# Rework of how the Gated DeltaNet 16×16 diagonal blocks move between the chunk layout and the solve layout, with per-group expansion and hand-over to the tensor engine

A Trainium2 kernel in raw Bass, reviewed for correctness before it was run.

## The reference

~~~python
import jax, jax.numpy as jnp
from jax import lax
import numpy as np
D_MODEL = 1024
BATCH = 1
SEQ = 1024
DEPTH = 1
N_META = 16
CHUNK = 64
HG_HEADS = 4
HG_DK = 128
HG_DV = 128
GDN_HEADS = 4
GDN_DK = 128
GDN_DV = 128
CONV_W = 4
HG_WIDTH = HG_HEADS * HG_DK
GDN_WIDTH = GDN_HEADS * GDN_DV
D_MIX = HG_WIDTH + GDN_WIDTH
IN_COLS = 4 * HG_WIDTH + 4 * GDN_WIDTH + 2 * GDN_HEADS
EPS = 1e-6
kernel_name = "hymba_hgrn2_gated_deltanet_layer"
def rmsnorm(x, w):
    xf = x.astype(jnp.float32)
    y = xf * lax.rsqrt(jnp.mean(xf * xf, axis=-1, keepdims=True) + EPS)
    return (y * w.astype(jnp.float32)).astype(x.dtype)
def gated_rmsnorm(o, z, w):
    of = jnp.transpose(o, (0, 2, 1, 3)).astype(jnp.float32)
    y = of * lax.rsqrt(jnp.mean(of * of, axis=-1, keepdims=True) + EPS) * w.astype(jnp.float32)
    B, T = y.shape[0], y.shape[1]
    return (y.reshape(B, T, -1) * jax.nn.silu(z.astype(jnp.float32))).astype(z.dtype)
def heads(a, H):
    B, T, _ = a.shape
    return jnp.transpose(a.reshape(B, T, H, -1), (0, 2, 1, 3))
def causal_conv(x, w):
    C = x.shape[-1]
    return lax.conv_general_dilated(x, w[:, None, :].astype(x.dtype), window_strides=(1,),
                                    padding=((CONV_W - 1, 0),),
                                    dimension_numbers=('NWC', 'WIO', 'NWC'),
                                    feature_group_count=C)
def to_chunks(a, C):
    B, H, T = a.shape[:3]
    return jnp.moveaxis(a.reshape((B, H, T // C, C) + a.shape[3:]), 2, 0)
def from_chunks(o):
    nc, B, H, C, d = o.shape
    return jnp.moveaxis(o, 0, 2).reshape(B, H, nc * C, d)
def run_chunked(step, inputs, S0, C):
    xs = tuple(to_chunks(a, C) for a in inputs)
    S, o = lax.scan(step, S0, xs)
    return S, from_chunks(o)
def causal_mixer(step, inputs, S0):
    meta = tuple(a[:, :, :N_META] for a in inputs)
    real = tuple(a[:, :, N_META:] for a in inputs)
    S, o_meta = run_chunked(step, meta, S0, N_META)
    _, o_real = run_chunked(step, real, S, CHUNK)
    return jnp.concatenate([o_meta, o_real], axis=2)
def hgrn2_chunk(S, inp):
    q, k, v, logf = inp
    C = q.shape[2]
    G = jnp.cumsum(logf, axis=2)
    causal = jnp.tril(jnp.ones((C, C), dtype=bool))
    diff = G[:, :, :, None, :] - G[:, :, None, :, :]
    decay = jnp.exp(jnp.where(causal[None, None, :, :, None], diff, -jnp.inf))
    A = jnp.einsum('bhtd,bhtsd,bhsd->bhts', q, decay, k)
    o = jnp.einsum('bhts,bhsv->bhtv', A, v) + jnp.einsum('bhtd,bhdv->bhtv', q * jnp.exp(G), S)
    G_last = G[:, :, -1]
    S_new = jnp.exp(G_last)[..., None] * S + jnp.einsum(
        'bhsd,bhsv->bhdv', k * jnp.exp(G_last[:, :, None, :] - G), v)
    return S_new, o
def gdn_chunk(S, inp):
    q, k, v, g, beta = inp
    C = q.shape[2]
    dv = v.shape[-1]
    gam = jnp.cumsum(g, axis=-1)
    diff = gam[..., :, None] - gam[..., None, :]
    strict = jnp.tril(jnp.ones((C, C), dtype=bool), -1)
    incl = jnp.tril(jnp.ones((C, C), dtype=bool))
    dec_strict = jnp.exp(jnp.where(strict, diff, -jnp.inf))
    dec_incl = jnp.exp(jnp.where(incl, diff, -jnp.inf))
    A = beta[..., None] * jnp.einsum('bhtd,bhsd->bhts', k, k) * dec_strict
    lhs = jnp.eye(C, dtype=A.dtype) + A
    rhs = jnp.concatenate([beta[..., None] * v, (beta * jnp.exp(gam))[..., None] * k], axis=-1)
    sol = lax.linalg.triangular_solve(lhs, rhs, left_side=True, lower=True)
    U, W = sol[..., :dv], sol[..., dv:]
    u = U - jnp.einsum('bhtd,bhdv->bhtv', W, S)
    qk = jnp.einsum('bhtd,bhsd->bhts', q, k) * dec_incl
    o = jnp.einsum('bhtd,bhdv->bhtv', q * jnp.exp(gam)[..., None], S) + jnp.einsum('bhts,bhsv->bhtv', qk, u)
    g_last = gam[..., -1]
    S_new = jnp.exp(g_last)[..., None, None] * S + jnp.einsum(
        'bhsd,bhsv->bhdv', k * jnp.exp(g_last[..., None] - gam)[..., None], u)
    return S_new, o
def hybrid_layer(h, norm_w, w_in, conv_w, lower_bound, hg_norm_w, gdn_A_log, gdn_dt_bias, gdn_norm_w, w_out):
    B, T, _ = h.shape
    f32 = jnp.float32
    u = rmsnorm(h, norm_w)
    proj = jnp.einsum('btd,dc->btc', u, w_in)
    cuts = np.cumsum([HG_WIDTH, HG_WIDTH, HG_WIDTH, HG_WIDTH, 3 * GDN_WIDTH, GDN_WIDTH, GDN_HEADS])
    hg_q, hg_f, hg_i, hg_z, gd_qkv, gd_z, gd_a, gd_b = jnp.split(proj, [int(c) for c in cuts], axis=-1)
    q = heads(jax.nn.silu(hg_q.astype(f32)), HG_HEADS)
    lb = lower_bound.astype(f32)
    f = lb + (1.0 - lb) * jax.nn.sigmoid(hg_f.astype(f32))
    k = heads(1.0 - f, HG_HEADS)
    logf = heads(jnp.log(f), HG_HEADS)
    v = heads(hg_i.astype(f32), HG_HEADS)
    S0 = jnp.zeros((B, HG_HEADS, HG_DK, HG_DV), f32)
    o_hg = causal_mixer(hgrn2_chunk, (q, k, v, logf), S0)
    y_hg = gated_rmsnorm(o_hg, hg_z, hg_norm_w)
    qkv = jax.nn.silu(causal_conv(gd_qkv, conv_w).astype(f32))
    gq, gk, gv = jnp.split(qkv, 3, axis=-1)
    gq = heads(gq, GDN_HEADS)
    gk = heads(gk, GDN_HEADS)
    gv = heads(gv, GDN_HEADS)
    gq = gq * lax.rsqrt(jnp.sum(gq * gq, -1, keepdims=True) + EPS) * (GDN_DK ** -0.5)
    gk = gk * lax.rsqrt(jnp.sum(gk * gk, -1, keepdims=True) + EPS)
    g = -jnp.exp(gdn_A_log.astype(f32)) * jax.nn.softplus(gd_a.astype(f32) + gdn_dt_bias.astype(f32))
    g = jnp.transpose(g, (0, 2, 1))
    beta = jnp.transpose(jax.nn.sigmoid(gd_b.astype(f32)), (0, 2, 1))
    S0g = jnp.zeros((B, GDN_HEADS, GDN_DK, GDN_DV), f32)
    o_gd = causal_mixer(gdn_chunk, (gq, gk, gv, g, beta), S0g)
    y_gd = gated_rmsnorm(o_gd, gd_z, gdn_norm_w)
    y = jnp.concatenate([y_hg, y_gd], axis=-1)
    return jnp.einsum('btc,cd->btd', y, w_out).astype(h.dtype)
def setup_inputs(seed: int = 0) -> dict:
    key = jax.random.key(seed)
    ks = jax.random.split(key, 14)
    f32 = jnp.float32
    x = jax.random.normal(ks[0], (BATCH, SEQ, D_MODEL), f32)
    meta_tokens = jax.random.normal(ks[1], (N_META, D_MODEL), f32)
    norm_w = 1.0 + 0.02 * jax.random.normal(ks[2], (DEPTH, D_MODEL), f32)
    w_in = jax.random.normal(ks[3], (DEPTH, D_MODEL, IN_COLS), f32) * D_MODEL ** -0.5
    conv_w = jax.random.normal(ks[4], (DEPTH, CONV_W, 3 * GDN_WIDTH), f32) * CONV_W ** -0.5
    hg_lb_logits = 0.5 * jax.random.normal(ks[5], (DEPTH + 1, HG_WIDTH), f32)
    hg_norm_w = 1.0 + 0.02 * jax.random.normal(ks[6], (DEPTH, HG_DV), f32)
    gdn_A_log = jnp.log(jax.random.uniform(ks[7], (DEPTH, GDN_HEADS), f32, 1.0, 16.0))
    dt = jnp.exp(jax.random.uniform(ks[8], (DEPTH, GDN_HEADS), f32, jnp.log(0.001), jnp.log(0.1)))
    gdn_dt_bias = dt + jnp.log(-jnp.expm1(-dt))
    gdn_norm_w = 1.0 + 0.02 * jax.random.normal(ks[9], (DEPTH, GDN_DV), f32)
    w_out = jax.random.normal(ks[10], (DEPTH, D_MIX, D_MODEL), f32) * D_MIX ** -0.5
    final_norm_w = 1.0 + 0.02 * jax.random.normal(ks[11], (D_MODEL,), f32)
    return {"x": x, "meta_tokens": meta_tokens, "norm_w": norm_w, "w_in": w_in, "conv_w": conv_w,
            "hg_lb_logits": hg_lb_logits, "hg_norm_w": hg_norm_w, "gdn_A_log": gdn_A_log,
            "gdn_dt_bias": gdn_dt_bias, "gdn_norm_w": gdn_norm_w, "w_out": w_out,
            "final_norm_w": final_norm_w}
def reference(x, meta_tokens, norm_w, w_in, conv_w, hg_lb_logits, hg_norm_w, gdn_A_log,
              gdn_dt_bias, gdn_norm_w, w_out, final_norm_w):
    B = x.shape[0]
    meta = jnp.broadcast_to(meta_tokens[None].astype(x.dtype), (B, N_META, D_MODEL))
    h = jnp.concatenate([meta, x], axis=1)
    lower_bounds = jnp.cumsum(jax.nn.softmax(hg_lb_logits.astype(jnp.float32), axis=0), axis=0)
    for l in range(DEPTH):
        h = h + hybrid_layer(h, norm_w[l], w_in[l], conv_w[l], lower_bounds[l], hg_norm_w[l],
                             gdn_A_log[l], gdn_dt_bias[l], gdn_norm_w[l], w_out[l])
    y = rmsnorm(h, final_norm_w)
    return y[:, N_META:]
_drawn_inputs = setup_inputs
def setup_inputs(seed=0):
    import zlib
    import numpy as np
    out = dict(_drawn_inputs(seed))
    spreads = {}
    factors = {'norm_w': 3.43, 'hg_norm_w': 7.387, 'gdn_norm_w': 7.229, 'final_norm_w': 2.829}
    for name, (base, spread) in spreads.items():
        noise = np.random.default_rng([zlib.crc32(name.encode()), seed]).standard_normal(out[name].shape)
        drawn = base * np.exp(spread * noise) if base else spread * noise
        out[name] = __import__('jax').numpy.asarray(drawn.astype(out[name].dtype))
    for name, factor in factors.items():
        out[name] = (out[name] * factor).astype(out[name].dtype)
    return out
~~~

## The kernel before

This version passed the check below.

Parts that the change does not touch are left out, as marked.

~~~python
from contextlib import ExitStack
import concourse.bass as bass
from concourse import mybir
F32 = mybir.dt.float32
F32R = mybir.dt.float32r
U8 = mybir.dt.uint8
ALU = mybir.AluOpType
ACT = mybir.ActivationFunctionType
P = 128
D = 1024
KT = D // P
HEADS = 4
META = 16
SEQ = 1024
NC = 1 + SEQ // P
NT = NC * P
PAD = P - META
TOK = NT - PAD
NG = 3
GC = NC // NG
GW = GC * P
LEVELS = 7
WIDTH = HEADS * P
GD_COLS = 4 * WIDTH
AB_COLS = 8 * WIDTH
EPS = 1e-6
PIECES = ((0, 352), (352, 352), (704, 336))
PARTS = KT
RING = 6
CONVW = 4
OUT_K = KT - 2
TILES = SEQ // P
GD_KINDS = (1, 2, 0, 3)
BASE = 4
BLK = 1 << BASE
BLKS = P // BLK
ROWS = BLKS * NC
def live(g):
    return range(1 if g == 0 else 0, GC)
def first(g):
    return live(g)[0] * P
class Bank:
    def __init__(self, names, ring=RING):
        self.at = {n: (i % ring, i // ring) for i, n in enumerate(names)}
def hybrid_layer(nc, x, meta_tokens, norm_w, w_in, conv_w, lb_logits, hg_norm_w, A_log, dt_bias,
# ... lines 46 to 48 left out
    def sb(name, shape, dt=F32, stack=ctx):
        used[name] = used.get(name, 0) + 1
        name += f"_{used[name]}" if used[name] > 1 else ""
        return stack.enter_context(nc.sbuf_tensor(name, shape, dt))
    gam_dram = nc.dram_tensor("gamma_scratch", [HEADS * NC, P], F32, kind="Internal").ap()
    y_dram = nc.dram_tensor("y_scratch", [OUT_K, P, NT], F32, kind="Internal").ap()
# ... lines 55 to 62 left out
    raw = [sb(f"w_raw{i}", [P, KT, P]) for i in range(2)]
    wh = [sb(f"w_high{i}", [P, KT, P], F32R) for i in range(2)]
    wl = [sb(f"w_low{i}", [P, KT, P], F32R) for i in range(2)]
    hq, hth, hv, hz = (sb(n, [P, NT]) for n in ("hg_q", "hg_th", "hg_v", "hg_z"))
    xq, xk, xv = (sb(n, [P, NT]) for n in ("gd_xq", "gd_xk", "gd_xv"))
    gz = sb("gd_z", [P, NT])
    DT = sb("decay", [P, NT])
    gam = sb("gamma", [P, HEADS, NC])
    cols = sb("gate_cols", [P, HEADS, 6, NC])
    ident = sb("ident", [P, P])
    tri = sb("tri", [P, P])
    mask_st = sb("mask_st", [P, LEVELS + 1, P], U8)
    mask_ts = sb("mask_ts", [P, LEVELS - 1 - BASE, P], U8)
    blk_inv = sb("blk_inv", [P, BLK * BLK + BLK])
    blk_mask = sb("blk_mask", [P, BLKS])
    blk_dram = [nc.dram_tensor(f"blk_scratch{i}", [ROWS + BLKS, BLK * BLK], F32, kind="Internal").ap() for i in range(3)]
    prm = sb("prm_t", [P, 66])
    f_ab = sb("f_ab", [P, 2, HEADS])
    zero3 = sb("zero3", [P, CONVW - 1])
    neg_half = sb("neg_half", [P, 1])
    y_last = sb("y_last_hg", [P, GW])
    bank = [ctx.enter_context(nc.psum_tensor(f"mix{i}", [P, 512], F32)) for i in range(RING)]
    pbank = [ctx.enter_context(nc.psum_tensor(f"proj{i}", [P, 512], F32)) for i in range(2)]
    PRM_NORM, PRM_LB, PRM_HGN, PRM_GDN = 48, 56, 64, 65
    SEM_LO, SEM_HALF = min(nc.free_semaphores), len(nc.free_semaphores) // 2
    sems, sem_st, phase = {}, [ExitStack()], [0]
    def sem(name):
        if name not in sems:
            assert len(sems) < SEM_HALF
            num = SEM_LO + phase[0] % 2 * SEM_HALF + len(sems)
            sems[name] = sem_st[0].enter_context(nc.semaphore(f"{name}_{phase[0]}", num=num))
        return sems[name]
    def common():
        return ([sem(f"mix_full{i}") for i in range(RING)], [sem(f"mix_free{i}") for i in range(RING)],
                [sem(f"raw_loaded{i}") for i in range(2)], sem("w_high"), sem("w_low"), sem("last_stored"),
                sem("piece_done"), sem("piece_out"), sem("eps_added"))
    mix_full, mix_free, raw_loaded, w_high, w_low, last_stored, piece_done, piece_out, eps_added = common()
    def rsqrt(pool, dst, src, eps, added, n):
        pool.tensor_scalar(src, src, eps, None, ALU.add).then_inc(added, 1)
        pool.wait_ge(added, n)
        return pool.tensor_tensor(dst, src, neg_half[:, 0:1].broadcast_to([P, dst.shape[-1]]), ALU.pow)
    def end_block():
        nonlocal mix_full, mix_free, raw_loaded, w_high, w_low, last_stored, piece_done, piece_out, eps_added
# ... lines 106 to 112 left out
    def y_rows(row, lo, hi):
        return y_dram[bass.ds(row, 1), :, lo:hi].rearrange("a p t -> (a p) t")
    def store_y(sp, plan, g, row, yb, y_out):
        freed(sp, plan, ("ty", g))
        sp.dma_start(y_rows(row, g * GW + first(g), (g + 1) * GW), yb[g][:, first(g):GW]).then_inc(y_out[g], 16)
    def store_last(sp, row):
        sp.dma_start(y_rows(row, (NG - 1) * GW, NT), y_last[:, :]).then_inc(last_stored, 16)
    def full(eng, plan, name):
        b, n = plan.at[name]
        eng.wait_ge(mix_full[b], n + 1)
        return bank[b]
    def freed(eng, plan, name):
        b, n = plan.at[name]
        eng.wait_ge(mix_free[b], n + 1)
    def take(pe, plan, name):
        b, n = plan.at[name]
        if n:
            pe.wait_ge(mix_free[b], n)
        return bank[b], mix_full[b]
    def bank_free(plan, name):
        return mix_free[plan.at[name][0]]
# ... lines 134 to 159 left out
    LOW_PARTS = 4
    def split_low(pool, n, part=None):
# ... lines 162 to 165 left out
        if part in (None, LOW_PARTS - 1):
            last.then_inc(w_low, 1)
    def take_piece(act, idx, split=True):
        j, g = divmod(idx, len(PIECES))
        t0, tw = PIECES[g]
# ... lines 171 to 176 left out
    CONV_IN, CONV_OUT = (hz, hq, hv), (xq, xk, xv)
    def take_gd_front(act, idx, split=True):
        j, g = divmod(idx, len(PIECES))
        t0, tw = PIECES[g]
# ... lines 181 to 186 left out
        if split and g == len(PIECES) - 1 and j < 3:
            split_high(act, j + 2)
    def tap_of(tap, kind):
        c = (tap * 3 + kind) * HEADS
        return prm[:, c:c + 1]
# ... lines 192 to 207 left out
    def decay_keep(dve, g, ready):
        dve.wait_ge(ready, g + 1)
        d = DT[:, g * GW:(g + 1) * GW].rearrange("p (c t) -> p c t", c=GC)
        dve.tensor_tensor(d, d, tri[:, :].unsqueeze(1).broadcast_to([P, GC, P]), ALU.mult)
    def tile_cols(kind, j, h):
        return w_in_v[:, :, bass.ds(h * P + j * WIDTH + (GD_COLS if kind == "gd" else 0), P)]
    s1 = ExitStack()
    XS = 8
    DIAGS = 3
# ... lines 217 to 240 left out
    BESIDE = {6: range(0, 3), 7: range(3, 6), 8: range(6, 2 * PARTS)}
    AHEAD = 3
    with nc.Block() as block:
# ... lines 244 to 256 left out
        def _(sp):
# ... lines 258 to 273 left out
            load_tile(0, tile_cols("gd", GD_KINDS[0], 0))
            sp.dma_start(pr[:, 0, :], A_log[0:1, :].broadcast_to([P, HEADS])).then_inc(prm_in, 16)
            sp.dma_start(pr[:, 1, :], dt_bias[0:1, :].broadcast_to([P, HEADS])).then_inc(prm_in, 16)
            for i in range(5, XS):
                load_x(i)
# ... lines 279 to 292 left out
        def rows_of(i):
            return META if i == 0 else P
        def low_part(eng, n):
            i, half = divmod(n, 2)
            w = rows_of(i)
            t0 = 0 if i == 0 else META + (i - 1) * P
            eng.wait_ge(u_high, n + 1)
            eng.tensor_tensor(ul[:, 4 * half:4 * half + 4, t0:t0 + w],
                              ut[n % 3][:, 0:4 * w].rearrange("p (k t) -> p k t", k=4),
# ... lines 302 to 304 left out
        def _(pool):
# ... lines 306 to 352 left out
            early_low(1)
            pool.memset(blk_inv[:, :], 0.0).then_inc(blk_set, 1)
            pool.wait_ge(blk_set, 1)
            pool.memset(blk_inv[:, 0:BLK * BLK:BLK + 1], 1.0)
            pool.memset(blk_mask[:, :], 1.0).then_inc(blk_set, 1)
            pool.wait_ge(blk_set, 2)
            pool.affine_select(out=blk_mask[:, :], in_=blk_mask[:, :], compare_op=ALU.is_ge, fill=0.0, base=0,
                               pattern=[[-BLK, BLKS]], channel_multiplier=1).then_inc(blk_set, 1)
            pool.wait_ge(blk_set, 3)
            pool.affine_select(out=blk_mask[:, :], in_=blk_mask[:, :], compare_op=ALU.is_ge, fill=0.0, base=BLK - 1,
# ... lines 363 to 372 left out
        def _(act):
# ... lines 374 to 396 left out
            def first_tap(j):
                kind = GD_KINDS[j]
                act.wait_ge(piece_out, 3 * (j + 1))
                act.activation(CONV_OUT[kind][:, PAD:NT], CONV_IN[kind][:, PAD - 3:NT - 3], ACT.Copy,
                               scale=tap_of(0, kind)).then_inc(tap0, 1)
            def conv_end(j):
                act.wait_ge(conv_done, j + 1)
                dst = CONV_OUT[GD_KINDS[j]][:, PAD:NT]
                act.activation(dst, dst, ACT.Silu).then_inc(silu, 1)
            for i in range(AHEAD):
                square_tile(i)
# ... lines 408 to 457 left out
        def _(dve):
# ... lines 459 to 511 left out
            dve.wait_ge(lb_step, 1)
            dve.tensor_tensor(lbw[:, 3:5, :], lg, lbw[:, 0:1, :].broadcast_to([P, 2, HEADS]), ALU.subtract).then_inc(lb_step, 1)
            for n in range(2 * NC):
                if n % 2 == 0 and n // 2 + AHEAD - 1 < NC:
# ... lines 516 to 581 left out
        def _(pe):
# ... lines 583 to 630 left out
            ap, done = take(pe, front, "gam")
            pe.matmul(ap[:, 0:HEADS * NC], tri[:, :], g_all, start=True, stop=True).then_inc(done, 1)
            ap, done = take(pe, front, "tot")
            pe.matmul(ap[:, 0:HEADS * NC], ones[:, :], g_all, start=True, stop=True).then_inc(done, 1)
            project(range(5 * PARTS, 5 * PARTS + 3))
            pe.wait_ge(gate_step, 10)
# ... lines 637 to 659 left out
    def pe_solve(pe, plan, c, r_done):
        ap, done = take(pe, plan, ("U", c))
        pe.wait_ge(r_done, c + 1)
        pe.matmul(ap[:, 0:P], M[:, chunk(c)], r[:, :], start=True, stop=True).then_inc(done, 1)
    def pe_apply(pe, plan, c):
        b = plan.at[("rec", c)][0]
# ... lines 666 to 717 left out
    def act_normed(act, plan, name, g, rstd_s, before, on_done):
# ... lines 719 to 723 left out
        last.then_inc(on_done, 1)
    def dve_finish(dve, plan, name, g, dst):
        src = full(dve, plan, (name, g))
        lo = first(g)
# ... lines 728 to 730 left out
    LAND = [DT[:, 0:D]]
    W_ROWS = (0, 1, 2, 4, 5, 6, 3, 7)
    HG_ROW, GD_ROW = 0, HEADS - 1
    LOW_DVE, LOW_POOL = range(4), range(4, KT)
    W_HIGH = {(0, 0): 2, (0, 1): 3, (0, 2): 4, (0, 3): 5, (1, 0): 6, (1, 1): 7}
# ... lines 736 to 751 left out
    SQUARES, RSTD = {11: 0, 20: 1, 27: 2}, {12: 0, 21: 1, 28: 2}
    NORMED, TURNED, FINISHED = {14: 0, 23: 1, 29: 2}, {17: 0, 26: 1, 30: 2}, {18: 0, 27: 1, 31: 2}
    def phase_hg(h):
# ... lines 755 to 759 left out
        X = [sb(f"level_x{i}", [P, GW], F32, st) for i in range(2)]
        A = [sb(f"hg_scores{i}", [P, GC, P], F32, st) for i in range(2)]
# ... lines 762 to 767 left out
        S = sb("hg_state", [P, P], F32, st)
# ... lines 769 to 774 left out
        TW = PIECES[0][1]
# ... lines 776 to 812 left out
        with nc.Block() as block:
# ... lines 814 to 831 left out
            def wo_split_high(act, k):
                if k >= OUT_K - 2:
                    act.wait_ge(wo_in[k - OUT_K + 2], 16)
                act.copy(woh[:, k, :], LAND[k]).then_inc(wo_high, 1)
            def wo_split_low(eng, k, done):
                eng.wait_ge(wo_high, k + 1)
                eng.tensor_tensor(wol[:, k, :], LAND[k], woh[:, k, :].bitcast(F32), ALU.subtract).then_inc(done, 1)
            def wo_low_done(eng, k):
                if k in LOW_DVE:
                    eng.wait_ge(wo_low_dve, k + 1)
                else:
                    eng.wait_ge(wo_low_pool, k - LOW_POOL[0] + 1)
            def out_part(pe, n):
                idx, k = divmod(n, OUT_K)
# ... lines 846 to 859 left out
            def take_out(dve, idx):
# ... lines 861 to 864 left out
                dve.tensor_tensor(HELD[t][:, cs], pbank[idx % 2][:, :], HELD[t][:, cs], ALU.add).then_inc(piece_out, 1)
            def slot_free(eng, n):
                if n >= 2:
                    g2, i2 = divmod(n - 2, LEVELS)
# ... lines 869 to 974 left out
            def take_gd(act, idx):
# ... lines 976 to 980 left out
                if j < 3:
# ... lines 982 to 994 left out
                    act.activation(cout[idx % 2][:, 0:tw], cin[idx % 3][:, 0:tw], ACT.Copy,
                                   scale=cw[:, 0, kind:kind + 1]).then_inc(tap0, 1)
                    if idx:
                        silu_piece(act, idx - 1)
# ... lines 999 to 1086 left out
            def _(dve):
                dve.tensor_copy(fc[:, 0:2], f_ab[:, :, bass.ds(h, 1)].rearrange("p a b -> p (a b)")).then_inc(par, 1)
                dve.tensor_copy(cw[:, :, :], prm[:, 0:3 * CONVW * HEADS].rearrange("p (j y h) -> p j y h", j=CONVW, y=3)[
                    :, :, :, bass.ds(h + 1 if more else h, 1)].rearrange("p j y h -> p j (y h)")).then_inc(par, 1)
                dve.wait_ge(par, 2)
                dve.tensor_scalar(fc[:, 2:3], fc[:, 1:2], -1.0, None, ALU.mult).then_inc(par, 1)
# ... lines 1093 to 1112 left out
                def extend(g, i):
# ... lines 1114 to 1118 left out
                    dve.tensor_tensor(pv_[:, :, 1, :], pv_[:, :, 1, :],
                                      pv_[:, :, 0, b - 1:b].broadcast_to([P, GW // (2 * b), b]), ALU.mult).then_inc(pre_done, 1)
                def merge(g, m):
                    if g + m == 0:
# ... lines 1123 to 1216 left out
            def _(pe):
# ... lines 1218 to 1233 left out
                def step_rec(g, i):
# ... lines 1235 to 1252 left out
                    ap, done = take(pe, plan, ("kv", g, i))
                    pe.matmul(ap[:, 0:P], ktok[:, chunk(i)], vtok[:, chunk(i)], start=True, stop=True).then_inc(done, 1)
                    project(("rec", g, i))
                def turn(name, g, src, which=range(GC)):
# ... lines 1257 to 1290 left out
                for n in parts[("end",)]:
                    if n == turned:
                        freed(pe, plan, ("o", NG - 1))
                        turn("ty", NG - 1, lambda i: on[:, chunk(i)])
                    (project_part if more else out_part)(pe, n)
        end_block()
        if not more:
            return st, yb
        st.close()
    def phase_gd(h):
# ... lines 1301 to 1303 left out
        N = sb("gd_n", [P, NT], F32, st)
        kn = sb("gd_kn", [P, GW], F32, st)
        blk_k = sb("blk_k", [P, BLK * BLK + BLK], F32, st)
        blk_invT = sb("blk_invT", [P, BLK * BLK], F32, st)
        blk_prod = sb("blk_prod", [P, 512], F32, st)
        blk_y = sb("blk_y", [P, 64], F32, st)
        blk_e, blk_n, blk_m = (sb(n, [P, NC * BLK], F32, st) for n in ("blk_e", "blk_n", "blk_m"))
        ss = ss_c
        sq = [sq_c, sb("gd_sq_q", [P, GW], F32, st)]
        MIXED = range(BASE, LEVELS)
        since = lambda g: 1 if g == 0 else 0
        names, parts, at = [], {}, 0
        def give(key, n):
# ... lines 1317 to 1319 left out
        A_ORDER = [("A1", 0), ("A1", 1), ("A2", 0), ("A3", 0), ("A1", 2), ("A2", 1), ("A3", 1), ("A2", 2), ("A3", 2)]
# ... lines 1321 to 1324 left out
        give(("blocks", 0), 10)
        give(("blocks", 1), 28)
        for i in MIXED:
            names += [("Y", i, g) for g in range(NG)] + [("Z", i, g) for g in range(NG)]
            names += [("TM", i, g) for g in range(NG)] if i < LEVELS - 1 else []
            give(("B1", i), 3)
            give(("B2", i), 4)
        give(("end",), PARTS * 4 * len(PIECES) - at)
        order = list(parts)
        plan = Bank(names)
        with nc.Block() as block:
            par = sem("gd_par")
            q_squared, rq_done = sem("q_squared"), sem("rq_done")
            ssq, rstd_s, kd_done = sem("gd_ssq"), sem("gd_rstd"), sem("gd_kd_done")
            blk_in, blk_step, blk_solved, blk_turned = (sem(n) for n in ("blk_in", "blk_step", "blk_solved", "blk_turned"))
            blk_weighed, blk_cut, blk_out, blk_mout, n_set, m_set = (
                sem(n) for n in ("blk_weighed", "blk_cut", "blk_out", "blk_mout", "gd_n_set", "gd_m_set"))
            n_in, m_in = sem("gd_n_in"), sem("gd_m_in")
            dec_in, dec_sub, dec_exp = sem("dec_in"), sem("dec_sub"), sem("dec_exp")
            wo_in = sem("wo_in")
            def take_hg(act, rng):
                for idx in pieces(rng):
                    take_piece(act, idx, split=more or idx < 3 * len(PIECES) - 1)
                    if not more and idx == 3 * len(PIECES) - 1:
                        y_split_high(act, 4)
            def take_low(pool, rng):
                for idx in pieces(rng):
                    j, g = divmod(idx, len(PIECES))
                    if g == len(PIECES) - 1 and j < 3:
                        (split_low if more or j < 2 else y_split_low)(pool, j + 2)
            def project(pe, rng):
                for n in rng:
                    project_part(pe, n)
            def skewed(t, of_rows):
                if of_rows:
                    return bass.AP(t.tensor, 0, [[NC * BLK, P], [BLK * BLK, NC], [1, BLK]])
                return bass.AP(t.tensor, 0, [[BLK * BLK, ROWS], [NC * BLK, BLK], [1, BLK]])
            def move_blocks(sp):
                rows3 = lambda t: t[:, :].rearrange("p (c j) -> p c j", c=NC)
                sq3 = lambda t: t[0:ROWS, 0:BLK * BLK].rearrange("r (i j) -> r i j", i=BLK)
                sp.wait_ge(blk_cut, NG)
                sp.dma_start(skewed(blk_dram[0], True), rows3(blk_e)).then_inc(blk_out, 16)
                sp.wait_ge(blk_out, 16)
                sp.dma_start(sq3(blk_k), skewed(blk_dram[0], False)).then_inc(blk_in, 16)
                freed(sp, plan, ("qk", NG - 1))
                if more:
                    load_decay(sp, h + 1, dec_in)
                sp.wait_ge(blk_solved, 1)
                sp.dma_start(skewed(blk_dram[1], False), sq3(blk_inv)).then_inc(blk_out, 16)
                sp.wait_ge(blk_turned, 1)
                sp.dma_start(skewed(blk_dram[2], False), sq3(blk_invT)).then_inc(blk_mout, 16)
                sp.wait_ge(blk_out, 32)
                sp.dma_start(rows3(blk_n), skewed(blk_dram[1], True)).then_inc(n_in, 16)
                sp.wait_ge(blk_mout, 16)
                sp.dma_start(rows3(blk_m), skewed(blk_dram[2], True)).then_inc(m_in, 16)
            def expand(eng, dst, src):
                cells = [P, NC, BLKS, BLK]
                return eng.tensor_tensor(dst[:, :].rearrange("p (c b j) -> p c b j", c=NC, b=BLKS),
                                         src[:, :].rearrange("p (c j) -> p c j", c=NC).unsqueeze(2).broadcast_to(cells),
                                         blk_mask[:, :].unsqueeze(1).unsqueeze(3).broadcast_to(cells), ALU.mult)
            @block.sync
            def _(sp):
                sp.sem_inc(raw_loaded[0], 16)
                load_weights(sp, 1, tile_cols("hg", 2, h))
                if h:
                    store_last(sp, h - 1)
                load_weights(sp, 2, tile_cols("hg", 3, h))
                if not more:
                    for k in (1, 2, 3):
                        load_wo(sp, k).then_inc(wo_in, 16)
                move_blocks(sp)
                if more:
                    load_weights(sp, 3, tile_cols("gd", GD_KINDS[0], h + 1))
                    load_weights(sp, 4, tile_cols("gd", GD_KINDS[1], h + 1))
# ... lines 1399 to 1406 left out
            def scale_rows(pool, g):
# ... lines 1408 to 1410 left out
                freed(pool, plan, ("tk", g))
                k3 = lambda t: t.rearrange("p (c t) -> p c t", c=GC)
                pool.tensor_tensor(k3(kd[:, g * GW:(g + 1) * GW]), k3(kn[:, :]),
                                   cc[:, 4, cs].unsqueeze(2).broadcast_to([P, GC, P]), ALU.mult).then_inc(kd_done, 1)
            @block.gpsimd
            def _(pool):
# ... lines 1417 to 1419 left out
                    if g == 1:
                        split_low(pool, 1)
                freed(pool, plan, ("qs", NG - 1))
                pool.tensor_tensor(rr[:, 1, :], ss[:, 1, :], neg_half[:, 0:1].broadcast_to([P, NC]), ALU.pow
                                   ).then_inc(rq_done, 1)
                for key in order:
                    if key == ("A1", 2):
                        freed(pool, plan, ("qk", NG - 1))
                    if key == ("blocks", 1):
                        pool.wait_ge(blk_turned, 1)
                        if more:
                            pool.wait_ge(dec_sub, NG)
                    take_low(pool, parts[key])
                    if key == ("blocks", 1):
                        pool.wait_ge(m_in, 16)
                        expand(pool, M, blk_m).then_inc(m_set, 1)
            @block.scalar
            def _(act):
                def measure(g):
                    src = full(act, plan, ("tk", g))
                    if g:
                        act.wait_ge(ssq, g)
                    for i in range(GC):
                        last = act.activation(sq[0][:, i * P:(i + 1) * P], src[:, i * P:(i + 1) * P], ACT.Square,
                                              accum_out=ss[:, 0, g * GC + i:g * GC + i + 1])
                    last.then_inc(ssq, 1)
                    if g:
                        full(act, plan, ("qs", g - 1))
                    act.activation(sq[1][:, :], xq[:, g * GW:(g + 1) * GW], ACT.Square,
                                   scale=float(P) ** 0.5).then_inc(q_squared, 1)
                    act.copy(vtok_c[:, g * GW:(g + 1) * GW], full(act, plan, ("tv", g))[:, 0:GW]
# ... lines 1451 to 1464 left out
                for i in MIXED:
# ... lines 1466 to 1469 left out
                    if more:
                        decay_exp(act, i - BASE, dec_sub, dec_exp)
                    take_hg(act, parts[("B1", i)])
                    if i < LEVELS - 1:
# ... lines 1474 to 1480 left out
            def _(dve):
                dve.tensor_copy(cc[:, :, :], cols[:, h, :, :]).then_inc(par, 1)
                dve.memset(S_c[:, :], 0.0)
                dve.wait_ge(par, 1)
                k3 = lambda t: t.rearrange("p (c t) -> p c t", c=GC)
                def norm(g):
                    dve.wait_ge(rstd_s, g + 1)
# ... lines 1488 to 1490 left out
                    dve.tensor_tensor(k3(kn[:, :]), k3(full(dve, plan, ("tk", g))[:, 0:GW]),
                                      rr[:, 0, g * GC:(g + 1) * GC].unsqueeze(2).broadcast_to([P, GC, P]),
                                      ALU.mult).then_inc(bank_free(plan, ("tk", g)), 1)
                def scores(g):
# ... lines 1495 to 1504 left out
                    freed(dve, plan, ("kk", g))
                    dve.tensor_tensor(osb[0][:, :].rearrange("p (c b j) -> p c b j", c=GC, b=BLKS),
                                      Lt[:, gs].rearrange("p (c b j) -> p c b j", c=GC, b=BLKS),
                                      blk_mask[:, :].unsqueeze(1).unsqueeze(3).broadcast_to([P, GC, BLKS, BLK]), ALU.mult
                                      ).then_inc(blk_weighed, 1)
                    dve.wait_ge(blk_weighed, g + 1)
                    dve.tensor_reduce(blk_e[:, g * GC * BLK:(g + 1) * GC * BLK].rearrange("p (c j) -> p c j", c=GC),
                                      osb[0][:, :].rearrange("p (c b j) -> p c j b", c=GC, b=BLKS),
                                      axis=mybir.AxisListType.X, op=ALU.add).then_inc(blk_cut, 1)
                    lo = first(g)
                    dve.tensor_tensor(QK[:, g * GW + lo:(g + 1) * GW], full(dve, plan, ("qk", g))[:, lo:GW], dec[:, lo:GW],
                                      ALU.mult).then_inc(bank_free(plan, ("qk", g)), 1)
                solved = [0]
                def link(ins):
                    solved[0] += 1
                    ins.then_inc(blk_step, 1)
                    dve.wait_ge(blk_step, solved[0])
                def solve_blocks():
                    rows = slice(0, ROWS)
                    k, v = blk_k[rows, :], blk_inv[rows, :]
                    dve.wait_ge(blk_in, 16)
                    link(dve.tensor_copy(v[:, BLK:BLK * BLK:2 * BLK + 2], k[:, 1:BLK * BLK:2 * BLK + 2]))
                    k4, v4 = (t.rearrange("p (q x) -> p q x", q=4) for t in (k, v))
                    cell = lambda t: t[rows, 0:16].rearrange("p (q t j) -> p q t j", q=4, t=2)
                    m0, m1, y = (cell(t) for t in (blk_prod[:, 0:16], blk_prod[:, 16:32], blk_y))
                    down = lambda ap: ap.unsqueeze(3).broadcast_to([ROWS, 4, 2, 2])
                    over = lambda ap: ap.unsqueeze(2).broadcast_to([ROWS, 4, 2, 2])
                    for s, m in enumerate((m0, m1)):
                        last = dve.tensor_tensor(m, down(k4[:, :, BLK * s + 2:BLK * s + 4]), over(v4[:, :, BLK * s:BLK * s + 2]), ALU.mult)
                    link(last)
                    link(dve.tensor_tensor(y, m0, m1, ALU.add))
                    for s, m in enumerate((m0, m1)):
                        last = dve.tensor_tensor(m, down(v4[:, :, 2 * BLK + 2 + s:4 * BLK:BLK]), over(y[:, :, s, :]), ALU.mult)
                    link(last)
                    low = v4[:, :, 2 * BLK:4 * BLK].rearrange("p q (t x) -> p q t x", t=2)[:, :, :, 0:2]
                    link(dve.tensor_tensor(low, m0, m1, ALU.add))
                    for b in (4, 8):
                        pairs = BLK // (2 * b)
                        at_ = lambda t, q: t[:, q * 2 * b * (BLK + 1):(q + 1) * 2 * b * (BLK + 1)][:, 0:2 * b * BLK].rearrange(
                            "p (t x) -> p t x", x=BLK)
                        prod = lambda q: blk_prod[rows, q * b ** 3:(q + 1) * b ** 3].rearrange("p (t j s) -> p t j s", t=b, j=b)
                        y = lambda q: blk_y[rows, q * b * b:(q + 1) * b * b].rearrange("p (t j) -> p t j", t=b)
                        cube = [ROWS, b, b, b]
                        for q in range(pairs):
                            kq, vq = at_(k, q), at_(v, q)
                            last = dve.tensor_tensor(prod(q), kq[:, 0:b, b:2 * b].rearrange("p s t -> p t s").unsqueeze(2).broadcast_to(cube),
                                                     vq[:, 0:b, 0:b].rearrange("p s j -> p j s").unsqueeze(1).broadcast_to(cube), ALU.mult)
                        link(last)
                        for q in range(pairs):
                            last = dve.tensor_reduce(y(q), prod(q), axis=mybir.AxisListType.X, op=ALU.add)
                        link(last)
                        for q in range(pairs):
                            vq = at_(v, q)
                            last = dve.tensor_tensor(prod(q), vq[:, b:2 * b, b:2 * b].unsqueeze(2).broadcast_to(cube),
                                                     y(q).rearrange("p s j -> p j s").unsqueeze(1).broadcast_to(cube), ALU.mult)
                        link(last)
                        for q in range(pairs):
                            last = dve.tensor_reduce(at_(v, q)[:, b:2 * b, 0:b], prod(q), axis=mybir.AxisListType.X, op=ALU.add)
                        if b == 4:
                            link(last)
                        else:
                            last.then_inc(blk_solved, 1)
                    dve.wait_ge(blk_solved, 1)
                    dve.tensor_copy(blk_invT[rows, :].rearrange("p (s t) -> p s t", s=BLK),
                                    v[:, 0:BLK * BLK].rearrange("p (t s) -> p s t", t=BLK)).then_inc(blk_turned, 1)
                norm(0)
                for g in range(NG):
                    if g + 1 < NG:
                        norm(g + 1)
                    scores(g)
                solve_blocks()
                if more:
                    for g in range(NG):
                        decay_diff(dve, h + 1, g, dec_in, dec_sub)
                dve.wait_ge(n_in, 16)
                expand(dve, N, blk_n).then_inc(n_set, 1)
                for i in MIXED:
                    for g in range(NG):
                        lo = since(g)
                        gs = slice(g * GW + lo * P, (g + 1) * GW)
                        part3 = lambda t: t.rearrange("p (c t) -> p c t", c=GC - lo)
                        src = part3(full(dve, plan, ("Z", i, g))[:, lo * P:GW])
                        dst, msk = (N, mask_ts[:, min(i, LEVELS - 2) - BASE, :]) if i < LEVELS - 1 else (M, mask_st[:, LEVELS, :])
                        dve.copy_predicated(part3(dst[:, gs]), msk.unsqueeze(1).broadcast_to([P, GC - lo, P]), src
                                            ).then_inc(bank_free(plan, ("Z", i, g)), 1)
                    if more:
                        decay_keep(dve, i - BASE, dec_exp)
                dve.wait_ge(rq_done, 1)
                dve.tensor_tensor(cc[:, 1, :], cc[:, 1, :], rr[:, 1, :], ALU.mult).then_inc(par, 1)
                dve.wait_ge(par, 2)
            @block.tensor
            def _(pe):
                def three(name, g, left, right=None, wait=None, lo=0):
# ... lines 1598 to 1600 left out
                    for i in range(lo, GC):
# ... lines 1602 to 1604 left out
                        else:
                            last = pe.matmul(ap[:, cs], left(i), right(i), start=True, stop=True)
                    last.then_inc(done, 1)
                full_c = lambda t, g: (lambda i: t[:, (g * GC + i) * P:(g * GC + i + 1) * P])
                part_c = lambda t: (lambda i: t[:, i * P:(i + 1) * P])
                for s, g in A_ORDER:
                    if s == "A1":
                        three(("tk", g), g, full_c(xk, g))
                        three(("tv", g), g, full_c(xv, g))
                    elif s == "A2":
                        three(("tkn", g), g, part_c(kn), wait=("tk", g))
                        ap, done = take(pe, plan, ("qs", g))
                        pe.wait_ge(q_squared, g + 1)
                        for i in range(GC):
                            last = pe.matmul(ap[:, i:i + 1], sq[1][:, i * P:(i + 1) * P], tri[:, P - 1:P],
                                             start=True, stop=True)
                        last.then_inc(done, 1)
                    else:
                        three(("kk", g), g, full_c(kT, g), full_c(kT, g), wait=("tkn", g))
                        three(("qk", g), g, full_c(kT, g), full_c(xq, g), lo=live(g)[0])
                    project(pe, parts[(s, g)])
                project(pe, parts[("blocks", 0)])
                project(pe, parts[("blocks", 1)])
                for i in MIXED:
                    if i == BASE:
                        pe.wait_ge(n_set, 1)
                    for g in range(NG):
                        three(("Y", i, g), g, full_c(Lt, g), full_c(N, g), wait=("Z", i - 1, g) if i > BASE else ("kk", g), lo=since(g))
                    project(pe, parts[("B1", i)])
                    if i == BASE:
                        pe.wait_ge(m_set, 1)
                    for g in range(NG):
                        if i > BASE:
                            freed(pe, plan, ("TM", i - 1, g))
                        l, rt = (M, Y) if i < LEVELS - 1 else (Y, M)
                        three(("Z", i, g), g, full_c(l, g), full_c(rt, g), wait=("Y", i, g), lo=since(g))
                    project(pe, parts[("B2", i)])
                    if i < LEVELS - 1:
                        for g in range(NG):
                            three(("TM", i, g), g, full_c(N, g), wait=("Z", i, g), lo=since(g))
                project(pe, parts[("end",)])
        end_block()
        st.close()
    for h in range(HEADS - 1):
        phase_gd(h)
        phase_hg(h)
    st = ExitStack()
    extra = [sb(f"landing{i}", [P, D], F32, st)[:, :] for i in range(3)]
    LAND += [*extra, xk[:, 0:D], xv[:, 0:D], DT[:, 0:D], extra[0]]
    HELD = [*LAND[2:], hth[:, 0:D], hq[:, 0:D]]
# ... lines 1655 to 1657 left out
    rso = sb("rs_o", [P, TILES], F32, st_hg)
    flat = lambda t: t[:, :, :].rearrange("p k c -> p (k c)")
    yh, yl = [flat(t) for t in wh], [flat(t) for t in wl]
    y_src = ((*yb, y_last), yc)
    res = [*(flat(t) for t in raw), *(t[:, 0:D] for t in (kT, QK, vtok_c, M, kd, hv))]
    fw, sqo = hz, gz
    ON_POOL = (1, 3)
    LAG = 2
    with nc.Block() as block:
# ... lines 1667 to 1672 left out
        def y_cols(g):
            lo = g * GW + first(g) - P
            return slice(lo, (g + 1) * GW - P), slice(first(g), GW)
        @block.sync
        def _(sp):
            sp.dma_start(fw[:, 0:D], final_norm_w.rearrange("(a c) -> a c", a=1).broadcast_to([P, D])).then_inc(fw_in, 16)
            for t in range(TILES):
                if t in ON_POOL:
# ... lines 1681 to 1686 left out
        def _(act):
            for g in range(NG):
                dst, src = y_cols(g)
                for n in range(2):
                    act.copy(yh[n][:, dst], y_src[n][g][:, src]).then_inc(y_high, 1)
            for t in range(TILES):
                act.wait_ge(summed, 2 * (t + 1))
# ... lines 1694 to 1763 left out
_INS = ["x", "meta_tokens", "norm_w", "w_in", "conv_w", "hg_lb_logits", "hg_norm_w", "gdn_A_log",
        "gdn_dt_bias", "gdn_norm_w", "w_out", "final_norm_w"]
def kernel(**inputs):
# ... lines 1767 to 1772 left out
    for name in _INS:
        a = _np.ascontiguousarray(inputs[name])
        arrays[f"in_{name}"] = a
        args.append(nc.dram_tensor(f"in_{name}", a.shape, _mybir.dt.from_np(a.dtype), kind="ExternalInput").ap())
    args.append(nc.dram_tensor("out_y", (1, SEQ, D), F32, kind="ExternalOutput").ap())
# ... lines 1778 to 1781 left out
~~~

## The change

The 16×16 diagonal blocks are cut from the score matrix, put one per partition, inverted there, and sent back to chunk layout. The change replaces the skewed DRAM round trips for the cut blocks and for the inverse with direct SBUF-to-SBUF copies, one per chunk. Only the transposed inverse still passes through DRAM. Copies start per group as soon as that group is cut, and `expand`, `n_set` and `m_set` become per-group, so the first level of products can start before all nine chunks have returned.

~~~diff
--- before.py
+++ after.py
@@ -74,9 +74,9 @@
     mask_st = sb("mask_st", [P, LEVELS + 1, P], U8)
     mask_ts = sb("mask_ts", [P, LEVELS - 1 - BASE, P], U8)
     blk_inv = sb("blk_inv", [P, BLK * BLK + BLK])
     blk_mask = sb("blk_mask", [P, BLKS])
-    blk_dram = [nc.dram_tensor(f"blk_scratch{i}", [ROWS + BLKS, BLK * BLK], F32, kind="Internal").ap() for i in range(3)]
+    blk_dram = nc.dram_tensor("blk_scratch", [ROWS, BLK * BLK], F32, kind="Internal").ap()
     prm = sb("prm_t", [P, 66])
     f_ab = sb("f_ab", [P, 2, HEADS])
     zero3 = sb("zero3", [P, CONVW - 1])
     neg_half = sb("neg_half", [P, 1])
@@ -1336,10 +1336,10 @@
             par = sem("gd_par")
             q_squared, rq_done = sem("q_squared"), sem("rq_done")
             ssq, rstd_s, kd_done = sem("gd_ssq"), sem("gd_rstd"), sem("gd_kd_done")
             blk_in, blk_step, blk_solved, blk_turned = (sem(n) for n in ("blk_in", "blk_step", "blk_solved", "blk_turned"))
-            blk_weighed, blk_cut, blk_out, blk_mout, n_set, m_set = (
-                sem(n) for n in ("blk_weighed", "blk_cut", "blk_out", "blk_mout", "gd_n_set", "gd_m_set"))
+            blk_weighed, blk_cut, blk_mout, n_set, m_set = (
+                sem(n) for n in ("blk_weighed", "blk_cut", "blk_mout", "gd_n_set", "gd_m_set"))
             n_in, m_in = sem("gd_n_in"), sem("gd_m_in")
             dec_in, dec_sub, dec_exp = sem("dec_in"), sem("dec_sub"), sem("dec_exp")
             wo_in = sem("wo_in")
             def take_hg(act, rng):
@@ -1354,34 +1354,39 @@
                         (split_low if more or j < 2 else y_split_low)(pool, j + 2)
             def project(pe, rng):
                 for n in rng:
                     project_part(pe, n)
-            def skewed(t, of_rows):
+            def cell_rows(t, c):
+                return t[c * BLKS:(c + 1) * BLKS, 0:BLK * BLK]
+            def cell_cols(t, c):
+                return t[:, c * BLK:(c + 1) * BLK]
+            def in_dram(of_rows):
+                t = blk_dram.tensor
                 if of_rows:
-                    return bass.AP(t.tensor, 0, [[NC * BLK, P], [BLK * BLK, NC], [1, BLK]])
-                return bass.AP(t.tensor, 0, [[BLK * BLK, ROWS], [NC * BLK, BLK], [1, BLK]])
+                    return bass.AP(t, 0, [[BLK * BLK, ROWS], [1, BLK * BLK]])
+                return bass.AP(t, 0, [[BLK, P], [BLKS * BLK * BLK, NC], [1, BLK]])
             def move_blocks(sp):
-                rows3 = lambda t: t[:, :].rearrange("p (c j) -> p c j", c=NC)
-                sq3 = lambda t: t[0:ROWS, 0:BLK * BLK].rearrange("r (i j) -> r i j", i=BLK)
-                sp.wait_ge(blk_cut, NG)
-                sp.dma_start(skewed(blk_dram[0], True), rows3(blk_e)).then_inc(blk_out, 16)
-                sp.wait_ge(blk_out, 16)
-                sp.dma_start(sq3(blk_k), skewed(blk_dram[0], False)).then_inc(blk_in, 16)
+                for g in range(NG):
+                    sp.wait_ge(blk_cut, g + 1)
+                    for c in range(g * GC, (g + 1) * GC):
+                        sp.dma_start(cell_rows(blk_k, c), cell_cols(blk_e, c)).then_inc(blk_in, 16)
                 freed(sp, plan, ("qk", NG - 1))
                 if more:
                     load_decay(sp, h + 1, dec_in)
                 sp.wait_ge(blk_solved, 1)
-                sp.dma_start(skewed(blk_dram[1], False), sq3(blk_inv)).then_inc(blk_out, 16)
-                sp.wait_ge(blk_turned, 1)
-                sp.dma_start(skewed(blk_dram[2], False), sq3(blk_invT)).then_inc(blk_mout, 16)
-                sp.wait_ge(blk_out, 32)
-                sp.dma_start(rows3(blk_n), skewed(blk_dram[1], True)).then_inc(n_in, 16)
+                for g in range(NG):
+                    for c in range(g * GC, (g + 1) * GC):
+                        sp.dma_start(cell_cols(blk_n, c), cell_rows(blk_inv, c)).then_inc(n_in, 16)
+                    if g == 0:
+                        sp.wait_ge(blk_turned, 1)
+                        sp.dma_start(in_dram(True), blk_invT[0:ROWS, :]).then_inc(blk_mout, 16)
                 sp.wait_ge(blk_mout, 16)
-                sp.dma_start(rows3(blk_m), skewed(blk_dram[2], True)).then_inc(m_in, 16)
-            def expand(eng, dst, src):
-                cells = [P, NC, BLKS, BLK]
-                return eng.tensor_tensor(dst[:, :].rearrange("p (c b j) -> p c b j", c=NC, b=BLKS),
-                                         src[:, :].rearrange("p (c j) -> p c j", c=NC).unsqueeze(2).broadcast_to(cells),
+                sp.dma_start(blk_m[:, :].rearrange("p (c j) -> p c j", c=NC), in_dram(False)).then_inc(m_in, 16)
+            def expand(eng, dst, src, g):
+                cells = [P, GC, BLKS, BLK]
+                return eng.tensor_tensor(dst[:, g * GW:(g + 1) * GW].rearrange("p (c b j) -> p c b j", c=GC, b=BLKS),
+                                         src[:, g * GC * BLK:(g + 1) * GC * BLK].rearrange("p (c j) -> p c j", c=GC
+                                                                                         ).unsqueeze(2).broadcast_to(cells),
                                          blk_mask[:, :].unsqueeze(1).unsqueeze(3).broadcast_to(cells), ALU.mult)
             @block.sync
             def _(sp):
                 sp.sem_inc(raw_loaded[0], 16)
@@ -1431,9 +1436,10 @@
                             pool.wait_ge(dec_sub, NG)
                     take_low(pool, parts[key])
                     if key == ("blocks", 1):
                         pool.wait_ge(m_in, 16)
-                        expand(pool, M, blk_m).then_inc(m_set, 1)
+                        for g in range(NG):
+                            expand(pool, M, blk_m, g).then_inc(m_set, 1)
             @block.scalar
             def _(act):
                 def measure(g):
                     src = full(act, plan, ("tk", g))
@@ -1521,9 +1527,9 @@
                     dve.wait_ge(blk_step, solved[0])
                 def solve_blocks():
                     rows = slice(0, ROWS)
                     k, v = blk_k[rows, :], blk_inv[rows, :]
-                    dve.wait_ge(blk_in, 16)
+                    dve.wait_ge(blk_in, 16 * NC)
                     link(dve.tensor_copy(v[:, BLK:BLK * BLK:2 * BLK + 2], k[:, 1:BLK * BLK:2 * BLK + 2]))
                     k4, v4 = (t.rearrange("p (q x) -> p q x", q=4) for t in (k, v))
                     cell = lambda t: t[rows, 0:16].rearrange("p (q t j) -> p q t j", q=4, t=2)
                     m0, m1, y = (cell(t) for t in (blk_prod[:, 0:16], blk_prod[:, 16:32], blk_y))
@@ -1575,10 +1581,11 @@
                 solve_blocks()
                 if more:
                     for g in range(NG):
                         decay_diff(dve, h + 1, g, dec_in, dec_sub)
-                dve.wait_ge(n_in, 16)
-                expand(dve, N, blk_n).then_inc(n_set, 1)
+                for g in range(NG):
+                    dve.wait_ge(n_in, 16 * GC * (g + 1))
+                    expand(dve, N, blk_n, g).then_inc(n_set, 1)
                 for i in MIXED:
                     for g in range(NG):
                         lo = since(g)
                         gs = slice(g * GW + lo * P, (g + 1) * GW)
@@ -1625,16 +1632,16 @@
                     project(pe, parts[(s, g)])
                 project(pe, parts[("blocks", 0)])
                 project(pe, parts[("blocks", 1)])
                 for i in MIXED:
-                    if i == BASE:
-                        pe.wait_ge(n_set, 1)
                     for g in range(NG):
+                        if i == BASE:
+                            pe.wait_ge(n_set, g + 1)
                         three(("Y", i, g), g, full_c(Lt, g), full_c(N, g), wait=("Z", i - 1, g) if i > BASE else ("kk", g), lo=since(g))
                     project(pe, parts[("B1", i)])
-                    if i == BASE:
-                        pe.wait_ge(m_set, 1)
                     for g in range(NG):
+                        if i == BASE:
+                            pe.wait_ge(m_set, g + 1)
                         if i > BASE:
                             freed(pe, plan, ("TM", i - 1, g))
                         l, rt = (M, Y) if i < LEVELS - 1 else (Y, M)
                         three(("Z", i, g), g, full_c(l, g), full_c(rt, g), wait=("Y", i, g), lo=since(g))
~~~

## The check

The check is the build for the chip, then a run in the instruction-level simulator with its race detector on. The run must end, and the outputs must be finite and agree with the reference within bounds. The ways it can end:

A. it passes
B. a data race: two accesses to the same memory (SBUF, PSUM or DRAM) that nothing orders, a PSUM bank conflict among them
C. a semaphore race: a wait that different increments can meet, or an increment or clear that is not ordered with a wait and can change what the wait sees
D. deadlock or hang: instructions wait on each other for ever, whether the build finds the cycle, the simulator stops, or the run times out
E. NaN or inf turns up in an output or on the way
F. wrong values: finite, but they differ from the reference by more than the check allows
G. a read of memory that was never written or still holds another tile's data, or an access out of bounds
H. the build refuses the kernel: no space, an operand or instruction that the hardware rules do not allow, or a check of the builder such as low-precision accumulation
I. the chip stops the program with an error

## The review, before the run

Sizes: NC=9, GC=3, NG=3, BLK=16, BLKS=8, ROWS=72.

**Layout.** The copy reads `blk_e[:, c*16:(c+1)*16]` ([128,16], p=16b+i) and writes `blk_k[c*8:(c+1)*8, 0:256]`. Flattened, 16p+j = 256b+16i+j, so block b lands in row 8c+b with entry (i,j) at 16i+j. The row order was 9b+c before and is 8c+b now. The solve treats rows independently and the return path uses the same order.

`in_dram(True)` writes 256(8c+b)+16i+j and `in_dram(False)` reads 16p+2048c+j, which is the same address. The highest is 2032+16384+15 = 18431, inside 72·256 = 18432. Safe.

**Build.** The direct copies have unequal shapes, [8,256] against [128,16], with equal element counts. Partitions sit in dim 0 on both sides. Every earlier DMA visible here keeps both sides the same shape, so a builder check on shapes is a lesser risk.

**Cut to solve.** `sp.wait_ge(blk_cut, g + 1)` covers the columns read, and DVE then writes other columns. Nine copies add 144 to `blk_in`, and DVE waits for `16 * NC` = 144. That is the whole total, so it is met only when every copy has landed. Safe.

**M path.** One DMA writes DRAM on `blk_mout`, SP waits 16, one DMA reads back on `m_in`, and Pool waits 16. Reuse of the single DRAM tensor by the next head follows Pool's wait and the block end. Safe.

**N path.** SP issues nine copies from `blk_inv` to `blk_n`, all on `n_in`. The only wait among them is `sp.wait_ge(blk_turned, 1)` after group 0. That waits for a DVE copy and says nothing about the three DMAs in flight. Between groups 1 and 2 there is no wait at all.

DVE then runs `dve.wait_ge(n_in, 16 * GC * (g + 1))`, with thresholds 48, 96 and 144. Only 144 is a full total. For 48 to mean that chunks 0–2 have landed, the increments must arrive in issue order. The Trainium skill's "DMA: Bandwidth & Descriptors" page says completion is not FIFO per issuing engine, and that two in-flight DMAs sharing a semaphore can satisfy an intermediate wait early.

With numbers: slowest dims 128 and 8 give k=8 engines, so the sequencer posts the other 8 increments of each copy at once. Six issued copies reach 48 with no byte proved landed. Even with whole +16 increments, any three of the nine can meet 48 and any six can meet 96.

`expand(dve, N, blk_n, 0)` may then read columns that a DMA is still writing. The same holds for group 1. Only group 2 is sound. The old code had one DMA on `n_in` and waited for 16.

Elsewhere the kernel uses a semaphore per transfer in flight where transfers are awaited one by one: `y_out[g]`, `raw_loaded[i]`, `wo_in[k - OUT_K + 2]`. This is the place that deserves the least trust. A detector that checks which increments can satisfy a wait should object at 48. If the simulator treats one queue as completing in order, it would pass.

**Hand-over to PE.** `n_set` and `m_set` each get three increments from one engine in order, and PE waits `g + 1` before using group g. DVE's later `copy_predicated` into N waits for Z, which PE issues after `n_set`. The Act writes of M follow TM, which comes after all three `m_set` waits. Safe.

**expand.** The slices are 384 and 48 wide, with cells [128,3,8,16] and a mask broadcast to match. Safe.

**Deadlock.** `load_decay` is still issued before SP waits on `blk_solved`. `blk_turned` needs only DVE. No cycle.

**Uninitialised reads.** All 144 columns of `blk_e`, rows 0–71 × 256 of `blk_k`, and all of `blk_n` and `blk_m` are written. Numerics are unchanged.

Chances: A 0.18, B 0.08, C 0.60, D 0.01, E 0.01, F 0.02, G 0.01, H 0.08, I 0.01.

Forecast: C.

## The result

The version failed with a semaphore race.

~~~text
SemaphoreRace: DVE (I-1374) waits for semaphore $213 gd_n_in_1 >= 48, which can be met by SP (I-1115) (incremented it to 16), SP (I-1116) (incremented it to 32), SP (I-1117) (incremented it to 48) and also by SP (I-1120) (incremented it to 64), SP (I-1121) (incremented it to 80), SP (I-1122) (incremented it to 96): on hardware the wait may pass after either.
~~~

## The repair

A later version passed the same check. Against the failing version:

~~~diff
--- before.py
+++ after.py
@@ -1333,19 +1333,19 @@
         order = list(parts)
         plan = Bank(names)
         with nc.Block() as block:
             par = sem("gd_par")
             q_squared, rq_done = sem("q_squared"), sem("rq_done")
             ssq, rstd_s, kd_done = sem("gd_ssq"), sem("gd_rstd"), sem("gd_kd_done")
             blk_in, blk_step, blk_solved, blk_turned = (sem(n) for n in ("blk_in", "blk_step", "blk_solved", "blk_turned"))
             blk_weighed, blk_cut, blk_mout, n_set, m_set = (
                 sem(n) for n in ("blk_weighed", "blk_cut", "blk_mout", "gd_n_set", "gd_m_set"))
-            n_in, m_in = sem("gd_n_in"), sem("gd_m_in")
+            n_in, m_in = [sem(f"gd_n_in{g}") for g in range(NG)], sem("gd_m_in")
             dec_in, dec_sub, dec_exp = sem("dec_in"), sem("dec_sub"), sem("dec_exp")
             wo_in = sem("wo_in")
             def take_hg(act, rng):
                 for idx in pieces(rng):
                     take_piece(act, idx, split=more or idx < 3 * len(PIECES) - 1)
                     if not more and idx == 3 * len(PIECES) - 1:
                         y_split_high(act, 4)
             def take_low(pool, rng):
                 for idx in pieces(rng):
@@ -1369,19 +1369,19 @@
                     sp.wait_ge(blk_cut, g + 1)
                     for c in range(g * GC, (g + 1) * GC):
                         sp.dma_start(cell_rows(blk_k, c), cell_cols(blk_e, c)).then_inc(blk_in, 16)
                 freed(sp, plan, ("qk", NG - 1))
                 if more:
                     load_decay(sp, h + 1, dec_in)
                 sp.wait_ge(blk_solved, 1)
                 for g in range(NG):
                     for c in range(g * GC, (g + 1) * GC):
-                        sp.dma_start(cell_cols(blk_n, c), cell_rows(blk_inv, c)).then_inc(n_in, 16)
+                        sp.dma_start(cell_cols(blk_n, c), cell_rows(blk_inv, c)).then_inc(n_in[g], 16)
                     if g == 0:
                         sp.wait_ge(blk_turned, 1)
                         sp.dma_start(in_dram(True), blk_invT[0:ROWS, :]).then_inc(blk_mout, 16)
                 sp.wait_ge(blk_mout, 16)
                 sp.dma_start(blk_m[:, :].rearrange("p (c j) -> p c j", c=NC), in_dram(False)).then_inc(m_in, 16)
             def expand(eng, dst, src, g):
                 cells = [P, GC, BLKS, BLK]
                 return eng.tensor_tensor(dst[:, g * GW:(g + 1) * GW].rearrange("p (c b j) -> p c b j", c=GC, b=BLKS),
                                          src[:, g * GC * BLK:(g + 1) * GC * BLK].rearrange("p (c j) -> p c j", c=GC
@@ -1577,19 +1577,19 @@
                 for g in range(NG):
                     if g + 1 < NG:
                         norm(g + 1)
                     scores(g)
                 solve_blocks()
                 if more:
                     for g in range(NG):
                         decay_diff(dve, h + 1, g, dec_in, dec_sub)
                 for g in range(NG):
-                    dve.wait_ge(n_in, 16 * GC * (g + 1))
+                    dve.wait_ge(n_in[g], 16 * GC)
                     expand(dve, N, blk_n, g).then_inc(n_set, 1)
                 for i in MIXED:
                     for g in range(NG):
                         lo = since(g)
                         gs = slice(g * GW + lo * P, (g + 1) * GW)
                         part3 = lambda t: t.rearrange("p (c t) -> p c t", c=GC - lo)
                         src = part3(full(dve, plan, ("Z", i, g))[:, lo * P:GW])
                         dst, msk = (N, mask_ts[:, min(i, LEVELS - 2) - BASE, :]) if i < LEVELS - 1 else (M, mask_st[:, LEVELS, :])
                         dve.copy_predicated(part3(dst[:, gs]), msk.unsqueeze(1).broadcast_to([P, GC - lo, P]), src
~~~

## Why

The fault is one semaphore counted cumulatively over several groups of DMAs in flight. `move_blocks` issues nine copies, each ending in `.then_inc(n_in, 16)`, three for each `g`. DVE then takes them group by group with `dve.wait_ge(n_in, 16 * GC * (g + 1))`. With `GC` = 3 the thresholds are 48, 96 and 144.

A wait for 48 is meant to say that chunks 0, 1 and 2 have landed in `blk_n`. The count can say only that increments worth 48 have arrived. Which copies they came from is fixed only if no later copy can raise the semaphore before the first three have finished, and nothing on SP provides that.

Between group 0 and group 1 SP executes `sp.wait_ge(blk_turned, 1)` and issues the copy of `blk_invT` to DRAM. `blk_turned` is raised by DVE's `tensor_copy` into `blk_invT`, which does not depend on any copy into `blk_n`. DVE raises it before it reaches its first wait on `n_in`. So the three copies of group 1 can be in flight together with those of group 0 while DVE waits for 48.

The message lists exactly this. SP I-1115 to I-1117 bring the count to 16, 32 and 48 in issue order. I-1120 to I-1122 bring it to 64, 80 and 96. The two missing numbers fit the one wait and the one DMA that the code places after group 0, so the two triples are groups 0 and 1. If increments of the second triple arrive first, the wait for 48 passes with a copy of group 0 unfinished. `expand(dve, N, blk_n, 0)` may then read columns that are still being written.

The message names only the wait for 48. By the same arithmetic the wait for 96 is open to group 2, since no wait at all stands between groups 1 and 2. That follows from the code; the run did not report it. The wait for 144 is the full total and has no second way to be met. The message does not list group 2 among the alternatives for 48, and nothing shown says why.

The old code also had a cumulative wait, on `blk_out`, for 16 and then 32. It was sound because SP itself waited for 16 before it issued the next DMA on that semaphore.

The repair is three changed lines, and all belong to the cure. `n_in` becomes a list of `NG` semaphores, the copies use `.then_inc(n_in[g], 16)`, and DVE waits with `dve.wait_ge(n_in[g], 16 * GC)`. Each semaphore now receives 48 in all, only from its group's three copies, and the wait asks for the whole 48. The copies of one group may finish in any order, and later groups cannot contribute. This supplies the missing ordering and does not merely hide the report.

The rest of the change was not the cause, because the repair keeps it and the check passes: the unequal-shape copies, the new row order, the single DRAM tensor, the per-group `expand`, `n_set` and `m_set`. `blk_in` also collects nine copies, but its only wait is for `16 * NC`, the full total.

## On a chip

It could do harm on a chip: DVE could expand stale `blk_n` columns into `N`, and later products would use a wrong inverse without any error being raised. This rests on the Trainium skill's "DMA: Bandwidth & Descriptors", which says that DMAs from one issuing engine need not complete in order and records stale reads on trn2 when DMAs in flight shared a semaphore. How often the timing here would expose it was not run.

## The review in hindsight

The review was right, in both the letter and the place. The deciding step was to ask, for each threshold, whether it is the semaphore's full total: "thresholds 48, 96 and 144. Only 144 is a full total." It also looked for a wait on SP that would hold back the later copies and found that `blk_turned` "says nothing about the three DMAs in flight".

The same test cleared `blk_in` at 144 of 144, which the repaired version bears out. The count of 8 early increments from each of six copies was more detail than the verdict needed. The sentence about any three of the nine already has the form of the tool's message, which counts whole increments of 16, though the message lists only six of the nine copies. No real flaw affects the forecast.

## What to carry to other kernels

When one DMA becomes several on the same semaphore, compare every wait with the sum of all increments that can have been issued on that semaphore before the wait passes. Check that the wait asks for the whole sum; a wait for a part of it does not say which transfers have landed, unless the rest was held back until that part had landed. To consume transfers group by group, give each group its own semaphore and wait for that group's full count, or make the issuer wait for one group's full count before it issues the next. The Trainium skill's "DMA: Bandwidth & Descriptors" gives the same rule: one semaphore for each slot in flight, since issue order on one engine is not completion order.
